# A change to a kernel

A Trainium2 kernel in Tile. Each change is traced through the code before it is run; then its result is given, and at the end why.

## The inputs

From the reference program:

~~~python
D_MODEL = 1024
BATCH = 1
SEQ = 256
DEPTH = 2
N_A_LAYERS = DEPTH // 2
N_B_LAYERS = DEPTH - N_A_LAYERS
D_FF = 256 * ((8 * D_MODEL // 3 + 255) // 256)
CONV_WIDTH = 3
HEAD_DIM = 64
N_HEADS = D_MODEL // (2 * HEAD_DIM)
Q_BLOCK = 128
EPS = 1e-6
LAMBDA_STD = 0.1
DEPTH_2 = 1
A_HEADS = 4
A_DK = 128
A_DV = 128
A_CHUNK = 64
A_QK_W = A_HEADS * A_DK
A_V_W = A_HEADS * A_DV
B_HEADS = 8
B_KV_GROUPS = 2
B_HPG = B_HEADS // B_KV_GROUPS
B_HEAD_DIM = 64
B_Q_W = B_HEADS * B_HEAD_DIM
B_KV_W = B_KV_GROUPS * B_HEAD_DIM
CMP_LEN = 32
CMP_STRIDE = 16
CMP_HIDDEN = 256
SEL_LEN = 64
SEL_TOPK = 16
WINDOW = 512
FORCE_SCORE = 1e4
NEG = -1e30
ROPE_THETA = 500000.0
ROT_DIM = B_HEAD_DIM // 4
D_FF_2 = 4 * D_MODEL
IN_SIZES = [A_QK_W, A_QK_W, A_V_W, A_V_W,
            B_Q_W, 6 * B_KV_W, 3 * B_HEADS,
            2 * D_MODEL]
N_IN = int(sum(IN_SIZES))
SPLIT_POINTS = [int(v) for v in np.cumsum(IN_SIZES)[:-1]]
_drawn_inputs = setup_inputs
def setup_inputs(seed=0):
    out = dict(first_inputs(seed))
    for name, value in second_inputs(seed + 1).items():
        if name != "x":
            out[name + "_2"] = value
    return out
def setup_inputs(seed=0):
    import zlib
    import numpy as np
    out = dict(_drawn_inputs(seed))
    spreads = {}
    factors = {'g_kv': 3.3,
     'g_subln': 4.71,
     'norm1_g_2': 7.3,
     'lb_param_2': 4.169,
     'hgrn_norm_g_2': 8.0,
     'cmp_pe_k_2': 23.133,
     'cmp_pe_v_2': 50.597,
     'cmp_w1_k_2': 3.743,
     'cmp_w2_k_2': 3.594,
     'norm2_g_2': 16.845,
     'final_g_2': 7.725}
    for name, (base, spread) in spreads.items():
        noise = np.random.default_rng([zlib.crc32(name.encode()), seed]).standard_normal(out[name].shape)
        drawn = base * np.exp(spread * noise) if base else spread * noise
        out[name] = __import__('jax').numpy.asarray(drawn.astype(out[name].dtype))
    for name, factor in factors.items():
        out[name] = (out[name] * factor).astype(out[name].dtype)
    return out
~~~

## The kernel

This version passes the check below. Parts that the changes do not touch are left out, as marked.

~~~python
import math
from contextlib import ExitStack, contextmanager
import numpy as np
import concourse.bass as bass
import concourse.tile as tile
from concourse import mybir
from concourse._compat import with_exitstack
F32 = mybir.dt.float32
F32R = mybir.dt.float32r
BF16 = mybir.dt.bfloat16
I32 = mybir.dt.int32
U8 = mybir.dt.uint8
AF = mybir.ActivationFunctionType
OP = mybir.AluOpType
AX = mybir.AxisListType
P = 128
T = 256
D = 1024
KD = D // P
FT = 22
FT2 = 32
LAG = 8
HB = 13
EPS = 1e-6
NEG = -1e30
LAMBDA_INIT = 0.8 - 0.6 * math.exp(-0.3)
MAGIC = 1.5 * 2.0 ** 23
PI_F = 3.1415925
GELU_C = math.sqrt(2.0 / math.pi)
C_ID, C_NEG, C_TRI, C_UP, C_IND, C_CADD, C_CBIN, C_FREQ, C_HH = 0, 128, 256, 384, 512, 514, 546, 578, 586
C_WC, C_SUB, C_NG, C_PE, C_W2K, C_W2V, C_LAM, C_N = 598, 622, 624, 752, 784, 1040, 1168, 1424
def _two_pi_parts():
    rest, parts = 2.0 * math.pi, []
    for _ in range(3):
        e = 2.0 ** (math.floor(math.log2(rest)) - 7)
        parts.append(math.floor(rest / e) * e)
        rest -= parts[-1]
    return parts + [rest]
TWO_PI_PARTS = _two_pi_parts()
# ... lines 40 to 48 left out
    for tb in range(2):
# ... lines 50 to 55 left out
def _plan():
    chunks = []
    pos = {"w": 0, "kv": 0}
    def add(n, w=1024, src="w", side=False):
        for _ in range(n // 2):
            chunks.append((src, pos[src], w, side))
            pos[src] += 1
    def ffn(nf, per, nq=2):
        add(4 * nq, side=True)
        add(LAG * per - 4 * nq)
        for f in range(LAG, nf, 2):
            add(2 * per)
            add(2)
        add(LAG)
    ffn(FT, 2, 1)
    add(8, side=True)
# ... lines 72 to 80 left out
    add(4, w=792, src="kv")
    add(4)
    add(4, w=792, src="kv")
# ... lines 84 to 91 left out
    def __init__(self, c, h, l):
        self.c, self.h, self.l = c, h, l
class Stream:
    RAW = 3
    SLOTS = 10
# ... lines 97 to 101 left out
        self.chunks, _ = _plan()
# ... lines 103 to 110 left out
    def load(self, fine=0):
        while self.loaded < (fine or self.n) and self.loaded < self.RAW + self.n_lo // 2:
            c = self.loaded
            src, i, w, _ = self.chunks[c]
            t = self.raw_pool.tile([P, 2, 1024], F32, name=f"raw{c}", tag="raw")
            ap = self.srcs[src][i]
            if fine:
                for k in range(2):
                    self.nc.sync.dma_start(t[:, k, :w], ap[:, k])
            else:
                self.nc.sync.dma_start(t[:, :, :w], ap)
            self.raw[c] = t
            self.loaded += 1
    def views(self, i, part):
        c, s = divmod(i, 2)
        _, _, w, side = self.chunks[c]
        r, d = self.raw[c], self.parts[i][part]
        if not side:
            return r[:, s, :w], d[:, :w]
        return (r[:, :, s * 512:s * 512 + 512].rearrange("p s (k c) -> p s k c", k=4),
                d.rearrange("p (k s c) -> p s k c", k=4, s=2))
    def hi(self):
        i = self.n_hi
        if i >= 2 * self.n or (i >= self.SLOTS and i - self.SLOTS not in self.free):
            return False
        self.load()
        if i // 2 not in self.raw:
            return False
        self.parts[i] = tuple(self.hl_pool.tile([P, 1024], F32R, name=f"{t}{i}", tag=t) for t in ("wh", "wl"))
        r, h = self.views(i, 0)
        self.nc.scalar.activation(h, r, AF.Copy)
        self.n_hi += 1
        return True
    def lo(self):
        i = self.n_lo
        if i >= self.n_hi:
            return False
        r, h = self.views(i, 0)
        _, l = self.views(i, 1)
        self.nc.vector.tensor_tensor(l, r, h.bitcast(F32), op=OP.subtract)
        self.n_lo += 1
        self.load()
        return True
    def pump(self, n=1):
        for _ in range(n):
            self.hi()
            self.lo()
    def take(self, n=1):
        out = []
        for c in range(self.taken, self.taken + n):
            while self.n_lo < 2 * c + 2:
                k = self.n_lo
                self.pump()
                assert self.n_lo > k, c
            (h0, l0), (h1, l1) = self.parts[2 * c], self.parts[2 * c + 1]
            out.append(Chunk(c, (h0, h1), (l0, l1)))
        self.taken += n
        return out
    def done(self, ch, s=None):
        for k in (0, 1) if s is None else (s,):
            self.free.add(2 * ch.c + k)
@with_exitstack
def tile_model(ctx: ExitStack, tc: tile.TileContext, w, wkv, x_in, gains, cst_in, pos_in, lbp, out):
    nc = tc.nc
    pool = ctx.enter_context(tc.tile_pool(name="sb", bufs=1))
    raw_pool = ctx.enter_context(tc.tile_pool(name="raw", bufs=Stream.RAW))
    hl_pool = ctx.enter_context(tc.tile_pool(name="hl", bufs=Stream.SLOTS))
    psum = ctx.enter_context(tc.tile_pool(name="ps", bufs=2, space=bass.MemoryType.PSUM))
    uid = [0]
    def sb(shape, tag, dt=F32, bufs=1):
        uid[0] += 1
        return pool.tile(shape, dt, name=f"{tag}_{uid[0]}", tag=tag, bufs=bufs)
    def ps(tag, n=512):
        uid[0] += 1
        return psum.tile([P, n], F32, name=f"{tag}_{uid[0]}", tag=tag)
    def bcast(src, off, n):
        return bass.AP(tensor=src.tensor, offset=src.offset + off, ap=[[0, P], [1, n]])
    st = Stream(nc, raw_pool, hl_pool, {"w": w, "kv": wkv})
    g0 = sb([1, D], "gain", bufs=2)
    nc.gpsimd.dma_start(g0, gains[0:1, :])
    x = sb([P, 2, D], "x")
    nc.sync.dma_start(x[:, 0], x_in[0:P, :])
    cst = sb([P, C_LAM], "cst")
    nc.scalar.dma_start(cst[:, :P], cst_in[:, :P])
    ident = cst[:, C_ID:C_ID + P]
    ones = sb([1, P], "ct")
    nc.vector.memset(ones, 1.0)
    half = sb([P, 8], "half")
    nc.vector.memset(half, -0.5)
    warm = sb([P, 1], "warm")
    nc.scalar.activation(warm, half[:, :1], AF.Silu)
    wc = cst[:, C_WC:C_WC + 24].rearrange("p (k j) -> p k j", j=3)
    def gain_load(i):
        g = sb([P, D], "gain", bufs=2)
        nc.sync.dma_start(g, bcast(gains, i * D, D))
        return g
    def rsqrt(ss, n, tag):
        k = ss.shape[-1]
        v = sb([P, k], tag + "v", bufs=2)
        r = sb([P, k], tag + "r", bufs=2)
        nc.vector.tensor_scalar(v, ss, 1.0 / n, EPS, op0=OP.mult, op1=OP.add)
        nc.gpsimd.tensor_tensor(r, v, half[:, :k], op=OP.pow)
        return r
    class Bound:
        def __init__(self, gpost, mul, gpre, kind="xt"):
            self.ids = (gpost, gpre)
            self.mul = mul
            self.kind = kind
            self.g = [None, None]
            self.xn = {}
            self.ss = {}
            self.v = {}
            self.t = {}
            self.r = {}
            self.xt = None
        def pre(self, n):
            return self.g[1][:, n * 512:(n + 1) * 512]
        def prep(self):
            for i in range(2):
                self.prep1(i)
        def prep1(self, i):
            if self.ids[i] is not None and self.g[i] is None:
                self.g[i] = gain_load(self.ids[i])
        def square(self, src, n, key):
            if n == 0:
                self.ss[key] = sb([P, 2], "ss", bufs=2)
            junk = sb([P, 512], "junk", BF16)
            nc.scalar.activation(junk, src, AF.Square, accum_out=self.ss[key][:, n:n + 1])
        def root(self, key, n):
            ss = self.ss[key]
            if n == 0:
                self.v[key] = sb([P, 2], "ssv", bufs=2)
                nc.vector.tensor_scalar(self.v[key][:, 0:1], ss[:, 0:1], 1.0 / D, EPS, op0=OP.mult, op1=OP.add)
                return
            v = self.v[key]
            nc.vector.scalar_tensor_tensor(v[:, 1:2], ss[:, 1:2], 1.0 / D, v[:, 0:1], op0=OP.mult, op1=OP.add)
            self.r[key] = sb([P, 1], "ssr", bufs=2)
            nc.gpsimd.tensor_tensor(self.r[key], v[:, 1:2], half[:, :1], op=OP.pow)
        def c1(self, tb, acc, n):
            c = slice(n * 512, (n + 1) * 512)
            if self.ids[0] is None:
                nc.vector.tensor_tensor(x[:, tb, c], acc, x[:, tb, c], op=OP.add)
                self.square(x[:, tb, c], n, tb)
            else:
                if n == 0:
                    self.t[tb] = sb([P, D], "tmp", bufs=2)
                self.square(acc, n, tb)
                nc.vector.scalar_tensor_tensor(self.t[tb][:, c], acc, self.mul, self.g[0][:, c], op0=OP.mult, op1=OP.mult)
            if n:
                self.root(tb, 0)
                self.root(tb, 1)
        def c2(self, tb):
            if self.ids[0] is None:
                return
            r = self.r[tb]
            for n in range(2):
                c = slice(n * 512, (n + 1) * 512)
                nc.vector.scalar_tensor_tensor(x[:, tb, c], self.t[tb][:, c], r, x[:, tb, c], op0=OP.mult, op1=OP.add)
                self.square(x[:, tb, c], n, tb)
        def c0(self, tb):
            ss = sb([P, 2], "ss", bufs=2)
            v = sb([P, 2], "ssv", bufs=2)
            junk = sb([P, D], "junk", BF16)
            nc.scalar.activation(junk, x[:, tb], AF.Square, accum_out=ss[:, 0:1])
            nc.vector.tensor_scalar(v[:, 0:1], ss[:, 0:1], 1.0 / D, EPS, op0=OP.mult, op1=OP.add)
            self.r[tb] = sb([P, 1], "ssr", bufs=2)
            nc.gpsimd.tensor_tensor(self.r[tb], v[:, 0:1], half[:, :1], op=OP.pow)
        def gain(self, tb, n):
            c = slice(n * 512, (n + 1) * 512)
            nc.vector.tensor_tensor(self.xn[tb][:, c], x[:, tb, c], self.pre(n), op=OP.mult)
        def scale(self, tb, n):
            c = slice(n * 512, (n + 1) * 512)
            nc.vector.tensor_scalar(self.xn[tb][:, c], self.xn[tb][:, c], self.r[tb], None, op0=OP.mult)
        def c3a(self, tb):
            self.xn[tb] = sb([P, D], "tmp", bufs=2)
            for n in range(2):
                self.gain(tb, n)
                if self.ids[0] is not None:
                    self.root(tb, n)
        def c3b(self, tb):
            self.scale(tb, 0)
            self.scale(tb, 1)
        def c3(self, tb):
            self.c3a(tb)
            self.c3b(tb)
        def fill(self, tb):
            if self.kind is None:
                return
            if tb == 0:
                self.xt = XT(self.kind)
            self.xt.fill(tb, self.xn[tb])
    class XT:
        def __init__(self, kind):
            if kind == "xt":
                self.h = sb([P, KD, T], "xth", F32R)
                self.l = sb([P, KD, T], "xtl", F32R)
                self.tiles = None
            else:
                self.tiles = [(htile(), htile()) for _ in range(KD // 2)]
        def H(self, k, tb=None):
            v = self.h[:, k] if self.tiles is None else self.tiles[k // 2][0][:, k % 2]
            return v if tb is None else v[:, tb * P:(tb + 1) * P]
        def L(self, k, tb=None):
            v = self.l[:, k] if self.tiles is None else self.tiles[k // 2][1][:, k % 2]
            return v if tb is None else v[:, tb * P:(tb + 1) * P]
        def fill(self, tb, xn):
            cs = slice(tb * P, (tb + 1) * P)
            for hf in range(2):
                pt = ps("tr")
                for j in range(4):
                    k = hf * 4 + j
                    nc.tensor.transpose(pt[:, j * P:(j + 1) * P], xn[:, k * P:(k + 1) * P], ident)
                if self.tiles is None:
                    ks = slice(hf * 4, hf * 4 + 4)
                    v = pt.rearrange("p (k t) -> p k t", k=4)
                    nc.scalar.activation(self.h[:, ks, cs], v, AF.Copy)
                    nc.vector.tensor_tensor(self.l[:, ks, cs], v, self.h[:, ks, cs].bitcast(F32), op=OP.subtract)
                else:
                    for j in range(2):
                        h, l = (t[:, :, cs] for t in self.tiles[hf * 2 + j])
                        v = pt[:, j * 2 * P:(j + 1) * 2 * P].rearrange("p (k t) -> p k t", k=2)
                        nc.scalar.activation(h, v, AF.Copy)
                        nc.vector.tensor_tensor(l, v, h.bitcast(F32), op=OP.subtract)
    def mm(o, a, b, start, stop):
        nc.tensor.matmul(o, lhsT=a, rhs=b, start=start, stop=stop)
    def ws_piece(o, ch, s, xt, ks=range(KD)):
        ks = list(ks)
        wh, wl = ch.h[s], ch.l[s]
        for i, k in enumerate(ks):
            c = slice(k * P, (k + 1) * P)
            mm(o, wh[:, c], xt.H(k), i == 0, False)
            mm(o, wh[:, c], xt.L(k), False, False)
            mm(o, wl[:, c], xt.H(k), False, i == len(ks) - 1)
    def xs_mm(o, ah, al, bh, bl, start, stop):
        mm(o, ah, bh, start, False)
        mm(o, al, bh, False, False)
        mm(o, ah, bl, False, stop)
    def row(acc, tb, n, h, ch, s, start, stop):
        t = slice(tb * P, (tb + 1) * P)
        c = slice(n * 512, (n + 1) * 512)
        xs_mm(acc(tb, n), h[0][:, t], h[1][:, t], ch.h[s][:, c], ch.l[s][:, c], start, stop)
    def new_acc():
        t = [ps("acc", D).rearrange("p (t c) -> p t c", t=2) for _ in range(2)]
        return lambda tb, n: t[n][:, tb]
    last = {}
    def split(dst, src):
        last["act"] = nc.scalar.activation(dst[:, 0], src, AF.Copy).ins
        last["dve"] = nc.vector.tensor_tensor(dst[:, 1], src, dst[:, 0].bitcast(F32), op=OP.subtract).ins
    class Order:
        def __init__(self):
            self.at = 0
            self.prev = {}
        def mark(self, keep):
            traced = nc.cur_bb.bb.instructions
            for i in traced[self.at:]:
                if i.engine not in (nc.tensor.engine, nc.scalar.engine, nc.vector.engine, nc.gpsimd.engine):
                    continue
                if keep and i.engine in self.prev:
                    tc.add_manual_dep(
                        i, self.prev[i.engine],
                        mybir.DependencyInfo(mybir.DependencyClass.NoSync, mybir.DependencyReason.DATA),
                        reason="ordered")
                self.prev[i.engine] = i.name
            self.at = len(traced)
    order = Order()
    @contextmanager
    def ordered():
        order.mark(False)
        yield
        order.mark(True)
    def later(f):
        with tc.issue_after(last["act"]), tc.issue_after(last["dve"]):
            f()
    def htile():
        return sb([P, 2, T], "h", F32R, bufs=HB)
    def stage_ab(bd, evac, nq=2):
        xt = bd.xt
        chunks = st.take(2 * nq)
# ... lines 389 to 391 left out
                    o = ps("mm")
# ... lines 393 to 408 left out
    def silu_tok(stg):
        def f(q, tb, o):
            v = o.rearrange("p (f s t) -> p f s t", f=2, s=2)
            h = sb([P, 2, P], "h", F32, bufs=HB)
            ev = sb([P, D], "ev", bufs=2)
            s_ = ev[:, :T].rearrange("p (f t) -> p f t", f=2)
            nc.scalar.activation(s_, v[:, :, 0], AF.Silu)
            nc.vector.tensor_tensor(h, s_, v[:, :, 1], op=OP.mult)
            stg[q, tb] = h
        return f
    def relu_tok(stg):
        def f(q, tb, o):
            h = sb([P, 4, P], "h", F32, bufs=HB)
            ev = sb([P, D], "ev", bufs=2)
            nc.scalar.activation(ev[:, :512], o, AF.Relu)
            nc.vector.scalar_tensor_tensor(h.rearrange("p f t -> p (f t)"), o, 0.0, ev[:, :512], op0=OP.max, op1=OP.mult)
            stg[q, tb] = h
        return f
    def copy_tok(stg):
        def f(q, tb, o):
            h = sb([P, 4, P], "h", F32, bufs=HB)
            nc.scalar.activation(h.rearrange("p f t -> p (f t)"), o, AF.Copy)
            stg[q, tb] = h
        return f
    def ab_T(stg, per_q, f0, n=2):
        o = ps("tr").rearrange("p (s t) -> p s t", s=2)
        for i in range(n):
            q, j = divmod(f0 + i, per_q)
            for tb in range(2):
                nc.tensor.transpose(o[:, i, tb * P:(tb + 1) * P], stg[q, tb][:, j], ident)
        return o
    def ffn_evac(o):
        ev = sb([P, 4, T], "ev", bufs=2)
        s, hf = ev[:, 0], ev[:, 1]
        nc.scalar.activation(s, o[:, 0], AF.Silu)
        nc.vector.tensor_tensor(hf, s, o[:, 1], op=OP.mult)
        h = htile()
        split(h, hf)
        return h[:, 0], h[:, 1]
    def relu_evac(o):
        o = o[:, 0]
        ev = sb([P, 4, T], "ev", bufs=2)
        s, hf = ev[:, 0], ev[:, 1]
        nc.scalar.activation(s, o, AF.Relu)
        nc.vector.scalar_tensor_tensor(hf, o, 0.0, s, op0=OP.max, op1=OP.mult)
        h = htile()
        split(h, hf)
        return h[:, 0], h[:, 1]
    class Tail:
        def __init__(self, hs, chunks, acc, first, bd):
            self.hs, self.chunks, self.acc, self.first, self.bd = hs, chunks, acc, first, bd
            self.n = len(hs)
        def row(self, tb, i):
            last = i == self.n - 1
            for n in range(2):
                row(self.acc, tb, n, self.hs[i], self.chunks[i // 2], i % 2, self.first and i == 0, last)
                if last:
                    self.bd.c1(tb, self.acc(tb, n), n)
            if tb:
                st.done(self.chunks[i // 2], i % 2)
        def lead(self):
            with ordered():
                for i in range(self.n - 1):
                    self.row(0, i)
                    st.pump()
        def close(self, at=None, ahead=0):
            bd, n = self.bd, self.n
            at = n - 1 if at is None else at
            with ordered():
                for i in range(at, n):
                    self.row(0, i)
                rows = list(range(ahead, n - 1))
                for i in rows[:2]:
                    self.row(1, i)
                st.hi()
                bd.c2(0)
                bd.c3a(0)
                st.hi()
                st.lo()
                bd.c3b(0)
                for i in rows[2:4]:
                    self.row(1, i)
                    st.hi()
                    st.lo()
                for i in rows[4:]:
                    self.row(1, i)
                    st.hi()
                st.lo()
                bd.fill(0)
                self.row(1, n - 1)
                st.hi()
                st.lo()
                bd.c2(1)
                bd.c3a(1)
                st.lo()
                bd.c3b(1)
                while st.lo():
                    pass
    def tail(hs, chunks, acc, first, bd):
        t = Tail(hs, chunks, acc, first, bd)
        t.lead()
        t.close()
    def ffn(bd, nf, per, out_bd, hooks, nq=2):
        stg = {}
        stage_ab(bd, (silu_tok if per == 2 else relu_tok)(stg), nq)
        xt = bd.xt
        evac = ffn_evac if per == 2 else relu_evac
        acc = new_acc()
        na = 4 * nq // per
        pq = 4 // per
        hs = [None] * nf
        late = list(range(0, na, 2))
        def ab_pair(f0):
            o = ab_T(stg, pq, f0)
            for i in range(2):
                h = htile()
                split(h, o[:, i])
                hs[f0 + i] = (h[:, 0], h[:, 1])
# ... lines 527 to 529 left out
                o = ps("mm").rearrange("p (s t) -> p s t", s=2)
# ... lines 531 to 556 left out
        tail(hs[nf - LAG:], st.take(LAG // 2), acc, False, out_bd)
    def conv(bd, out_bd):
        stg = {}
        stage_ab(bd, copy_tok(stg))
# ... lines 561 to 568 left out
                    o = got[n] = ps("mm").rearrange("p (s t) -> p s t", s=2)
# ... lines 570 to 597 left out
        acc = new_acc()
        tail(zs, st.take(4), acc, True, out_bd)
    def section(o, xt, tb, chunks, n, at=None):
        for k in range(KD):
            if at and k in at:
                at[k]()
            ch = chunks[k // 4]
            c = slice((k % 2) * n, (k % 2 + 1) * n)
            s = (k // 2) % 2
            xs_mm(o[:, :n], xt.H(k, tb), xt.L(k, tb), ch.h[s][:, c], ch.l[s][:, c], k == 0, k == KD - 1)
    def finish(chunks, n=2):
        for ch in chunks:
            st.done(ch)
            st.pump(n)
    b0 = Bound(None, 1.0, None)
    st.load(1)
    nc.sync.dma_start(x[:, 1], x_in[P:, :])
    st.load()
    g0b = [ps("acc", D)[:, :512] for _ in range(2)]
    for n in range(2):
        mm(g0b[n], ones, g0[:, n * 512:(n + 1) * 512], True, True)
    b0.pre = lambda n: g0b[n]
    with ordered():
        b0.c0(0)
        b0.c3(0)
        st.pump(1)
        st.pump(1)
        b0.c0(1)
# ... lines 626 to 628 left out
    def small_constants():
# ... lines 630 to 634 left out
        lam_p = sb([P, 2, 64], "opair", bufs=2)
        lam_in = sb([P, 256], "junk")
        nc.scalar.dma_start(lam_in, cst_in[:, C_LAM:])
        lam_v = lam_in.rearrange("p (a b d) -> p a b d", a=2, b=2)
        nc.vector.tensor_tensor(lam_p, lam_v[:, :, 0], lam_v[:, :, 1], op=OP.mult)
        nc.vector.tensor_reduce(lam_s, lam_p, axis=AX.X, op=OP.add)
# ... lines 641 to 649 left out
        for tb in range(2):
# ... lines 651 to 658 left out
        nc.scalar.activation(cos, ang, AF.Sin, scale=0.5)
# ... lines 660 to 667 left out
    negm = cst[:, C_NEG:C_NEG + P]
# ... lines 669 to 677 left out
    def kv_gain():
        kvb.prep1(1)
    def kv_pre():
        with ordered():
            for tb in range(2):
                kvb.c0(tb)
                kvb.c3(tb)
    def kv_fill():
        for tb in range(2):
            kvb.fill(tb)
# ... lines 688 to 691 left out
    def v_part(s, tb):
        if tb == 0:
            vch[s] = st.take(2)
        o = ps("mm")
        section(o, kvt, tb, vch[s], 512)
        nc.scalar.activation(v[:, tb, s * 512:(s + 1) * 512], o, AF.Copy)
        if tb:
            finish(vch[s])
# ... lines 700 to 705 left out
    def att_kq(h):
        ch = st.take()[0]
        o = ps("mm").rearrange("p (s t) -> p s t", s=2)
        ws_piece(o[:, 0], ch, 0, kvt)
        st.pump(1)
        ws_piece(o[:, 1], ch, 1, qx)
        st.done(ch)
        kq = sb([P, 2, T], "opair", bufs=2)
        nc.scalar.activation(kq[:, 0], o[:, 0], AF.Copy)
        nc.scalar.activation(kq[:, 1], o[:, 1], AF.Copy, scale=0.125)
        st.pump(1)
        return kq
    def att_scores(h, kq):
        sc = ps("acc", D).rearrange("p (c k) -> p c k", c=2)
        for c in range(2):
            r = slice(c * 64, c * 64 + 64)
            mm(sc[:, c, 0:256], kq[r, 1, P:], kq[r, 0], True, True)
            mm(sc[:, c, 256:384], kq[r, 1, :P], kq[r, 0, :P], True, True)
        return sc
    def att_soft(h, sc):
        ev = sb([P, D], "ev", bufs=2)
        dg = sc[:, :, 128:384].rearrange("p c (a k) -> p c a k", a=2)
        nc.vector.tensor_tensor(dg, dg, negm[:, None, None, :].to_broadcast([P, 2, 2, P]), op=OP.add)
        nm = sb([P, 4], "nm", bufs=2)
        p = ev[:, :768].rearrange("p (c k) -> p c k", c=2)
        sm = sb([P, 4], "sm", bufs=2)
        spans = (slice(0, 256), slice(256, 384))
        for i, sp in enumerate(spans):
            nc.vector.tensor_reduce(nm[:, 2 * i:2 * i + 2], sc[:, :, sp], axis=AX.X, op=OP.max, negate=True)
        for i, sp in enumerate(spans):
            for c in range(2):
                q = 2 * i + c
                nc.scalar.activation(p[:, c, sp], sc[:, c, sp], AF.Exp, bias=nm[:, q:q + 1], accum_out=sm[:, q:q + 1])
        r = sb([P, 4], "smr", bufs=2)
        nc.vector.reciprocal(r, sm)
        rl = sb([P, 4], "rl", bufs=2)
        nc.vector.tensor_scalar(rl, r, neglam, None, op0=OP.mult)
        at = sb([P, D], "tmp", bufs=2)
        for i, sp in enumerate(spans):
            nc.vector.tensor_scalar(p[:, 1, sp], p[:, 1, sp], rl[:, 2 * i + 1:2 * i + 2], None, op0=OP.mult)
            nc.vector.scalar_tensor_tensor(at[:, sp], p[:, 0, sp], r[:, 2 * i:2 * i + 1], p[:, 1, sp],
                                           op0=OP.mult, op1=OP.add)
        return at
    def att_T(h):
        pt = ps("tr")
        a = aa[h]
        for j in range(3):
            nc.tensor.transpose(pt[:, j * P:(j + 1) * P], a[:, j * P:(j + 1) * P], ident)
        nc.scalar.activation(a[:, 384:768], pt[:, :384], AF.Copy)
    def att_av(h):
        aT = aa[h][:, 384:768]
        o = ps("tr")
        hc = slice(h * P, (h + 1) * P)
        mm(o[:, 0:P], aT[:, 256:], v[:, 0, hc], True, True)
        mm(o[:, P:2 * P], aT[:, 0:P], v[:, 0, hc], True, False)
        mm(o[:, P:2 * P], aT[:, P:2 * P], v[:, 1, hc], False, True)
        i = h % 2 * 2
        ss = sb([P, 2], "oss", bufs=2)
        junk = sb([P, T], "junk", BF16)
# ... lines 765 to 771 left out
    def att_out(pr):
        hh, ll = htile(), htile()
        oxb[pr] = (hh, ll)
        op = opairs[pr]
        pt = ps("tr")
        for j in range(4):
            nc.tensor.transpose(pt[:, j * P:(j + 1) * P], op[:, j], ident)
        vv = pt.rearrange("p (h t) -> p h t", h=2)
        nc.scalar.activation(hh, vv, AF.Copy, scale=gsub_s)
        nc.vector.scalar_tensor_tensor(ll, vv, gsub_s, hh.bitcast(F32), op0=OP.mult, op1=OP.subtract)
    b5 = Bound(9, 1.0, 10)
    aa = {}
    for h in range(8):
        if h in (5, 6):
            v_part(1, h - 5)
        kq = att_kq(h)
        if h == 7:
            att_out(0)
            att_out(1)
            b5.prep()
        if h >= 2:
            att_T(h - 2)
        sc = att_scores(h, kq)
        if h >= 2:
            att_av(h - 2)
        aa[h] = att_soft(h, sc)
    acc0 = [ps("mm") for _ in range(2)]
    acc1 = []
    def acc(tb, n):
        if tb and not acc1:
            acc1.extend(ps("acc", D)[:, :512] for _ in range(2))
        return (acc0, acc1)[tb][n]
    wo = Tail([None] * KD, st.take(4), acc, True, b5)
    def outs(pr):
        for k in (2 * pr, 2 * pr + 1):
            wo.hs[k] = tuple(t[:, k % 2] for t in oxb[pr])
    outs(0)
    outs(1)
    with ordered():
        wo.row(0, 0)
        wo.row(0, 1)
        att_T(6)
        wo.row(0, 2)
        att_av(6)
        wo.row(0, 3)
        att_T(7)
        wo.row(1, 0)
        st.pump()
        att_av(7)
# ... lines 821 to 835 left out
    hv = lambda t: t.rearrange("p (h c) -> p h c", h=4)
# ... lines 837 to 843 left out
        m = sb([P, 4] + shape[1:], "junk")
# ... lines 845 to 852 left out
    def proj(dst, tb, chs, n, at=None):
        o = ps("mm")
        section(o, xt, tb, chs, n, at)
        nc.scalar.activation(dst, o[:, :n], AF.Copy)
    ch_1 = st.take(2)
    ch_q = st.take(2)
    for tb in range(2):
# ... lines 860 to 866 left out
    for tb in range(2):
# ... lines 868 to 873 left out
    def dup_T(tb, starts):
        du = sb([P, 4, 2, 64], "opair", bufs=2)
        for i, h in enumerate(starts):
            nc.vector.tensor_copy(du[:, 2 * i:2 * i + 2], hd[:, tb, h:h + 2, None, :].to_broadcast([P, 2, 2, 64]))
        pt = ps("tr")
        for j in range(4):
            nc.tensor.transpose(pt[:, j * P:(j + 1) * P], du[:, j].rearrange("p a d -> p (a d)"), ident)
        return hv(pt)
    for tb in range(2):
        cs = slice(tb * P, (tb + 1) * P)
        nc.scalar.activation(cT[:, :, cs], dup_T(tb, (8, 10)), AF.Copy)
    for tb in range(2):
# ... lines 886 to 894 left out
    for tb in range(2):
# ... lines 896 to 915 left out
    for tb in range(2):
# ... lines 917 to 923 left out
    glb = sb([P, 3, 2, 60], "junk")
    CM = 66
    def cmp_hidden(s):
        o = ps("mm")
# ... lines 928 to 947 left out
    def cmp_gelu():
        nc.vector.tensor_tensor(gl[1], gl[0], gl[0], op=OP.mult)
        nc.vector.tensor_scalar(gl[1], gl[1], 0.044715, 1.0, op0=OP.mult, op1=OP.add)
        nc.vector.tensor_tensor(gl[1], gl[1], gl[0], op=OP.mult)
        nc.scalar.activation(gl[2], gl[1], AF.Tanh, scale=GELU_C)
        nc.vector.tensor_scalar(gl[2], gl[2], 0.5, 0.5, op0=OP.mult, op1=OP.add)
        nc.vector.tensor_tensor(gl[0], gl[0], gl[2], op=OP.mult)
        ge = gl[0].rearrange("p (s m g n) -> p s m g n", s=2, m=2, g=2)
        nc.gpsimd.memset(gpad, 0.0)
        for hh in range(4):
            nc.vector.tensor_copy(gpad[:, :, :, hh, 0:15], ge[:, 1])
# ... lines 959 to 992 left out
        nc.vector.tensor_reduce(mx, t_, axis=AX.X, op=OP.max)
# ... lines 994 to 997 left out
    def cmp_T(tb, g):
        pt = ps("tr")
        nc.tensor.transpose(pt[:, :P], pcs[(2 * tb + g) % 2].rearrange("p h c -> p (h c)"), ident)
        t_ = sb([P, P], "pcT", bufs=2)
        nc.scalar.activation(t_, pt[:, :P], AF.Copy)
        pcT[tb, g] = t_
    def weight(co, tb, h, n, b0_, b1_):
        nc.vector.tensor_scalar(co, ssum[:, tb, h:h + n, b0_:b1_], 1e-30, None, op0=OP.max)
        nc.vector.reciprocal(co, co)
        gv = gates[:, tb].rearrange("p (h b) -> p h b", b=3)[:, h:h + n, b0_:b1_]
        nc.vector.tensor_tensor(co, co, gv, op=OP.mult)
    def cmp_av(tb, g):
        o = ps("tr")
        mm(o[:, :T], pcT[tb, g], vc[:, g], True, True)
        co = sb([P, 4, 1], "coc", bufs=2)
        weight(co, tb, 4 * g, 4, 0, 1)
        t_ = sb([P, 4, 64], "ct", bufs=1)
        nc.vector.tensor_tensor(t_, o[:, :T].rearrange("p (h d) -> p h d", h=4), co.to_broadcast([P, 4, 64]), op=OP.mult)
        y = yb[tb][:, T * g:T * g + T].rearrange("p (h d) -> p h d", h=4)
        nc.vector.tensor_tensor(y, y, t_, op=OP.add)
    pp, pT, avp = {}, {}, {}
    def nsa_scores(i):
        tb, h = divmod(i, 8)
        g = h // 4
        nk = (tb + 1) * P
        r = slice((h % 2) * 64, (h % 2) * 64 + 64)
        cs = slice(tb * P, (tb + 1) * P)
        sc = ps("acc", D).rearrange("p (b c) -> p b c", b=2)
        for b_ in range(2):
            mm(sc[:, b_, :nk], qkT(h // 2)[r, cs], qkT(4 + 2 * b_ + g)[r, :nk], True, True)
        return sc
    def nsa_soft(i, sc):
        tb, h = divmod(i, 8)
        nk = (tb + 1) * P
        dg = sc[:, :, nk - P:nk]
        nc.vector.tensor_tensor(dg, dg, negm[:, None, :].to_broadcast([P, 2, P]), op=OP.add)
        nm = sb([P, 2], "nnm", bufs=2)
        nc.vector.tensor_reduce(nm, sc[:, :, :nk], axis=AX.X, op=OP.max, negate=True)
        p = sb([P, 2, T], "h", bufs=HB)
        for b_ in range(2):
            nc.scalar.activation(p[:, b_, :nk], sc[:, b_, :nk], AF.Exp, bias=nm[:, b_:b_ + 1],
                                 accum_out=ssum[:, tb, h, 1 + b_:2 + b_])
        pp[i] = p
    def nsa_T(i):
        tb, h = divmod(i, 8)
        nb = tb + 1
        pt = ps("tr")
        for b_ in range(2):
            for kb in range(nb):
                j = b_ * nb + kb
                nc.tensor.transpose(pt[:, j * P:(j + 1) * P], pp[i][:, b_, kb * P:(kb + 1) * P], ident)
        t_ = sb([P, 512], "h", bufs=HB)
        nc.scalar.activation(t_[:, :2 * nb * P], pt[:, :2 * nb * P], AF.Copy)
        pT[i] = t_
    def nsa_av(i):
        tb, h = divmod(i, 8)
# ... lines 1054 to 1075 left out
        def part(tb, dst=dst, box=box):
            if tb == 0:
                box["c"] = st.take(2)
            proj(dst[:, tb], tb, box["c"], 512)
            if tb:
                finish(box["c"])
            else:
                st.pump(2)
        fill += [lambda part=part: part(0), lambda part=part: part(1)]
    at_ = {}
    def at(i, f, *a):
        at_.setdefault(i, []).append((f, a))
# ... lines 1088 to 1092 left out
        tb, g = divmod(n, 2)
# ... lines 1094 to 1111 left out
    mgs = []
# ... lines 1113 to 1115 left out
        o = ps("mm").rearrange("p (s t) -> p s t", s=2)
# ... lines 1117 to 1130 left out
    mx = sb([P, 512], "junk")
# ... lines 1132 to 1134 left out
    mx = sb([P, 512], "junk")
# ... lines 1136 to 1140 left out
    for tb in range(2):
# ... lines 1142 to 1145 left out
    qdT, kdT, am, ot = (sb([P, 4, P], "h", bufs=HB) for _ in range(4))
    nc.gpsimd.memset(am, 0.0)
    qz = sb([P, 4, 2, P], "ev", bufs=2)
    nc.gpsimd.memset(qz, 0.0)
    ss_ = sb([P, 2, 4, P], "ev", bufs=2)
    S = [ss_[:, 0], ss_[:, 1]]
    dec = sb([P, 2, 4, 2], "dec")
    tri = cst[:, C_TRI:C_TRI + P]
    up = cst[:, C_UP:C_UP + P]
    ind = cst[:, C_IND:C_IND + 2]
    kvp = {}
    def hg_sums(tb):
        o = ps("tr")
        mm(o, tri, af[:, tb], True, True)
        o2 = ps("tr")
        mm(o2, up, af[:, tb], True, True)
        od = ps("acc", D)
        for h in range(4):
            mm(od[:, 2 * h:2 * h + 2], af[:, tb, h * P:(h + 1) * P], ind, True, True)
        nc.scalar.activation(eb, o, AF.Exp)
        nc.scalar.activation(enb, o, AF.Exp, scale=-1.0)
        nc.scalar.activation(erem, o2, AF.Exp)
        nc.scalar.activation(dec[:, tb], od[:, :8].rearrange("p (h c) -> p h c", h=4), AF.Exp)
        nc.vector.tensor_tensor(aq[:, tb], aq[:, tb], eb, op=OP.mult)
        nc.vector.tensor_tensor(enb, kk[:, tb], enb, op=OP.mult)
        nc.vector.tensor_tensor(kk[:, tb], kk[:, tb], erem, op=OP.mult)
    def hg_T(tb):
        for src, dst in ((aq[:, tb], qdT), (enb, kdT)):
            pt = ps("tr")
            for h in range(4):
                nc.tensor.transpose(pt[:, h * P:(h + 1) * P], src[:, h * P:(h + 1) * P], ident)
            nc.scalar.activation(dst, hv(pt), AF.Copy)
            if dst is qdT:
                nc.scalar.activation(qz[:, :, 0, 0:64], hv(pt)[:, :, 0:64], AF.Copy)
                nc.scalar.activation(qz[:, :, 1, 64:], hv(pt)[:, :, 64:], AF.Copy)
    def hg_attn(tb):
        o = hv(ps("tr"))
        for h in range(4):
            mm(o[:, h], kdT[:, h], qdT[:, h], True, True)
        nc.vector.copy_predicated(am, trim, o)
        for c in range(2 - tb):
            o = hv(ps("acc", D)[:, :512])
            r = slice(c * 64, c * 64 + 64)
            for h in range(4):
                mm(o[:, h], kk[r, tb, h * P:(h + 1) * P], av_[r, tb, h * P:(h + 1) * P], True, True)
            kvp[2 * tb + c] = o
    def hg_state(n_):
        sn = S[(n_ + 1) % 2]
        if n_ == 0:
            nc.scalar.activation(sn, kvp[0], AF.Copy)
        else:
            tb, c = divmod(n_, 2)
            for h in range(4):
                nc.vector.scalar_tensor_tensor(sn[:, h], S[n_ % 2][:, h], dec[:, tb, h, c:c + 1], kvp[n_][:, h],
                                               op0=OP.mult, op1=OP.add)
    def hg_out(tb):
        oo = hv(ps("tr"))
        for h in range(4):
            mm(oo[:, h], am[:, h], av_[:, tb, h * P:(h + 1) * P], True, False)
            if tb:
                mm(oo[:, h], qz[:, h, 0], S[0][:, h], False, False)
            mm(oo[:, h], qz[:, h, 1], S[1][:, h], False, True)
        sq = sb([P, 4, P], "junk")
        nc.scalar.activation(sq, oo, AF.Square)
        ssq = sb([P, 4], "hss", bufs=2)
        nc.vector.tensor_reduce(ssq, sq, axis=AX.X, op=OP.add)
# ... lines 1212 to 1219 left out
    for tb in range(2):
# ... lines 1221 to 1234 left out
    class YX:
        def __init__(self, h, l, off):
            self.h, self.l, self.off = h, l, off
        def H(self, k):
            return self.h[:, k - self.off]
        def L(self, k):
            return self.l[:, k - self.off]
    def y_T(th, tl, tb, src):
        cs = slice(tb * P, (tb + 1) * P)
        pt = ps("tr")
        for j in range(4):
            nc.tensor.transpose(pt[:, j * P:(j + 1) * P], src[:, j * P:(j + 1) * P], ident)
        vv = hv(pt)
        nc.scalar.activation(th[:, :, cs], vv, AF.Copy)
        nc.vector.tensor_tensor(tl[:, :, cs], vv, th[:, :, cs].bitcast(F32), op=OP.subtract)
    yb_h, yb_l = (sb([P, 4, T], "tmp", F32R, bufs=2) for _ in range(2))
    for tb in range(2):
        y_T(yb_h, yb_l, tb, yb[tb])
    while len(mgs) < KD:
        mg_piece()
    for g_ in mgs:
        nc.scalar.activation(g_, g_, AF.Sigmoid)
    brs = st.take(4)
    ya_h, ya_l = sb([P, KD, T], "xth", F32R)[:, :4], sb([P, KD, T], "xtl", F32R)[:, :4]
    ob = [ps("acc", D).rearrange("p (m t) -> p m t", m=4) for _ in range(2)]
    for m in range(KD):
        ws_piece(ob[m // 4][:, m % 4], brs[m // 2], m % 2, YX(yb_h, yb_l, 4), range(4, 8))
        nc.vector.tensor_tensor(mgs[m][:, 1], mgs[m][:, 1], ob[m // 4][:, m % 4], op=OP.mult)
    ms = []
    for m in range(KD):
        o = ps("mm")[:, :T]
        if m == 0:
            for tb in range(2):
                y_T(ya_h, ya_l, tb, ag[:, tb])
        ws_piece(o, brs[m // 2], m % 2, YX(ya_h, ya_l, 0), range(0, 4))
        if m % 2:
            st.done(brs[m // 2])
            st.pump(2)
        ev = sb([P, 4, T], "ev", bufs=2)
        nc.vector.tensor_tensor(ev[:, 0], mgs[m][:, 0], o, op=OP.mult)
        nc.vector.tensor_tensor(ev[:, 2], ev[:, 0], mgs[m][:, 1], op=OP.add)
        h = htile()
        split(h, ev[:, 2])
        ms.append((h[:, 0], h[:, 1]))
    b7.prep()
    acc = new_acc()
    tail(ms, st.take(4), acc, True, b7)
    class Final(Bound):
        def c1(self, tb, acc, n):
            Bound.c1(self, tb, acc, n)
            if n == 0:
                self.t[tb] = sb([P, D], "tmp", bufs=2)
                nc.vector.tensor_tensor(self.t[tb][:, :512], x[:, tb, :512], self.pre(0), op=OP.mult)
        def c3a(self, tb):
            pass
        def c3b(self, tb):
            o, r = self.t[tb], self.r[tb]
            nc.scalar.activation(o[:, :512], o[:, :512], AF.Copy, scale=r)
            nc.vector.scalar_tensor_tensor(o[:, 512:], x[:, tb, 512:], r, self.pre(1), op0=OP.mult, op1=OP.mult)
            nc.scalar.dma_start(out[0, tb * P:(tb + 1) * P, :512], o[:, :512])
            nc.sync.dma_start(out[0, tb * P:(tb + 1) * P, 512:], o[:, 512:])
    b8 = Final(None, 1.0, 15, None)
    ffn(b7, FT2, 1, b8, {20: b8.prep})
_OUT = ((1, T, D), "float32")
def _pack(v):
    f = np.float32
    _, nchunks = _plan()
    w = np.empty((nchunks, P, 2, 1024), f)
    pos = 0
    def put(a):
        nonlocal pos
        w[pos // 2:(pos + len(a)) // 2] = a.reshape(-1, 2, P, 1024).transpose(0, 2, 1, 3)
        pos += len(a)
    def cols(a):
        k, n = a.shape
        return a.reshape(k // P, P, n // P, P).transpose(2, 1, 0, 3).reshape(n // P, P, k)
    def rows(a):
        return a.reshape(a.shape[0] // P, P, a.shape[1])
    def sect(a):
        n = a.shape[1]
        return a.reshape(4, 2, P, n).transpose(0, 2, 1, 3).reshape(4, P, 2 * n)
    def ffn(ups, down):
        nf = ups[0].shape[1] // P
        u = np.stack([cols(a) for a in ups], 1)
        dn = rows(down)
        put(u[:LAG].reshape(-1, P, 1024))
        for i in range(LAG, nf, 2):
            put(u[i:i + 2].reshape(-1, P, 1024))
            put(dn[i - LAG:i - LAG + 2])
        put(dn[nf - LAG:])
    def glu(l, j):
        ffn([v["w_ffn_gate"][l, j], v["w_ffn_up"][l, j]], v["w_ffn_down"][l, j])
# ... lines 1327 to 1334 left out
    kq = np.stack([cols(kv[:, :1024]), cols(v["w_q"][0])], 1).reshape(16, P, 1024)
# ... lines 1336 to 1358 left out
    def const(at, a):
        cst[:, at:at + a.shape[-1]] = a
# ... lines 1361 to 1381 left out
def kernel(**inputs):
# ... lines 1383 to 1387 left out
    for name, a in arrays.items():
        feeds[f"in_{name}_dram"] = a
        args.append(nc.dram_tensor(f"in_{name}_dram", a.shape, mybir.dt.from_np(a.dtype), kind="ExternalInput").ap())
    args.append(nc.dram_tensor("out_0_dram", _OUT[0], mybir.dt.from_np(np.dtype(_OUT[1])), kind="ExternalOutput").ap())
# ... lines 1392 to 1396 left out
~~~

## The check

Each version is built for the chip and then run in the instruction-level simulator with its race detector on. The run must end, and the outputs must be finite and agree with the reference within bounds. A version can fail by a data race, a semaphore race, a deadlock, NaN or inf, wrong values, a read of memory that it has not written, or a refusal by the build. The simulator fills memory that was never written with NaN and refuses most reads of bytes that still belong to an earlier tile. Tile gives a tile its slot at its first write; tiles of one tag take their slots in the order in which the code first writes them, while other ready work may be reordered; a deadlock over slots is found when the kernel is built.

## Change 1, to the kernel above

~~~diff
--- before.py
+++ after.py
@@ -22,6 +22,7 @@
 LAG = 8
 HB = 13
 EPS = 1e-6
+SQ = 1.0 / math.sqrt(D)
 NEG = -1e30
 LAMBDA_INIT = 0.8 - 0.6 * math.exp(-0.3)
 MAGIC = 1.5 * 2.0 ** 23
@@ -180,9 +181,9 @@
     def sb(shape, tag, dt=F32, bufs=1):
         uid[0] += 1
         return pool.tile(shape, dt, name=f"{tag}_{uid[0]}", tag=tag, bufs=bufs)
-    def ps(tag, n=512):
+    def ps(tag):
         uid[0] += 1
-        return psum.tile([P, n], F32, name=f"{tag}_{uid[0]}", tag=tag)
+        return psum.tile([P, 512], F32, name=f"{tag}_{uid[0]}", tag=tag, bufs=4 if tag == "acc" else 2)
     def bcast(src, off, n):
         return bass.AP(tensor=src.tensor, offset=src.offset + off, ap=[[0, P], [1, n]])
     st = Stream(nc, raw_pool, hl_pool, {"w": w, "kv": wkv})
@@ -235,17 +236,15 @@
             if n == 0:
                 self.ss[key] = sb([P, 2], "ss", bufs=2)
             junk = sb([P, 512], "junk", BF16)
-            nc.scalar.activation(junk, src, AF.Square, accum_out=self.ss[key][:, n:n + 1])
+            nc.scalar.activation(junk, src, AF.Square, scale=SQ, accum_out=self.ss[key][:, n:n + 1])
         def root(self, key, n):
             ss = self.ss[key]
             if n == 0:
-                self.v[key] = sb([P, 2], "ssv", bufs=2)
-                nc.vector.tensor_scalar(self.v[key][:, 0:1], ss[:, 0:1], 1.0 / D, EPS, op0=OP.mult, op1=OP.add)
+                self.v[key] = sb([P, 1], "ssv", bufs=2)
+                nc.vector.tensor_scalar(self.v[key], ss[:, 0:1], EPS, None, op0=OP.add)
                 return
-            v = self.v[key]
-            nc.vector.scalar_tensor_tensor(v[:, 1:2], ss[:, 1:2], 1.0 / D, v[:, 0:1], op0=OP.mult, op1=OP.add)
             self.r[key] = sb([P, 1], "ssr", bufs=2)
-            nc.gpsimd.tensor_tensor(self.r[key], v[:, 1:2], half[:, :1], op=OP.pow)
+            nc.gpsimd.tensor_scalar(self.r[key], ss[:, 1:2], self.v[key], -0.5, op0=OP.add, op1=OP.pow)
         def c1(self, tb, acc, n):
             c = slice(n * 512, (n + 1) * 512)
             if self.ids[0] is None:
@@ -256,9 +255,7 @@
                     self.t[tb] = sb([P, D], "tmp", bufs=2)
                 self.square(acc, n, tb)
                 nc.vector.scalar_tensor_tensor(self.t[tb][:, c], acc, self.mul, self.g[0][:, c], op0=OP.mult, op1=OP.mult)
-            if n:
-                self.root(tb, 0)
-                self.root(tb, 1)
+            self.root(tb, n)
         def c2(self, tb):
             if self.ids[0] is None:
                 return
@@ -268,13 +265,11 @@
                 nc.vector.scalar_tensor_tensor(x[:, tb, c], self.t[tb][:, c], r, x[:, tb, c], op0=OP.mult, op1=OP.add)
                 self.square(x[:, tb, c], n, tb)
         def c0(self, tb):
-            ss = sb([P, 2], "ss", bufs=2)
-            v = sb([P, 2], "ssv", bufs=2)
+            ss = sb([P, 1], "ss0", bufs=2)
             junk = sb([P, D], "junk", BF16)
-            nc.scalar.activation(junk, x[:, tb], AF.Square, accum_out=ss[:, 0:1])
-            nc.vector.tensor_scalar(v[:, 0:1], ss[:, 0:1], 1.0 / D, EPS, op0=OP.mult, op1=OP.add)
+            nc.scalar.activation(junk, x[:, tb], AF.Square, scale=SQ, accum_out=ss)
             self.r[tb] = sb([P, 1], "ssr", bufs=2)
-            nc.gpsimd.tensor_tensor(self.r[tb], v[:, 0:1], half[:, :1], op=OP.pow)
+            nc.gpsimd.tensor_scalar(self.r[tb], ss, EPS, -0.5, op0=OP.add, op1=OP.pow)
         def gain(self, tb, n):
             c = slice(n * 512, (n + 1) * 512)
             nc.vector.tensor_tensor(self.xn[tb][:, c], x[:, tb, c], self.pre(n), op=OP.mult)
@@ -350,8 +345,8 @@
         c = slice(n * 512, (n + 1) * 512)
         xs_mm(acc(tb, n), h[0][:, t], h[1][:, t], ch.h[s][:, c], ch.l[s][:, c], start, stop)
     def new_acc():
-        t = [ps("acc", D).rearrange("p (t c) -> p t c", t=2) for _ in range(2)]
-        return lambda tb, n: t[n][:, tb]
+        t = [ps("acc") for _ in range(4)]
+        return lambda tb, n: t[2 * tb + n]
     last = {}
     def split(dst, src):
         last["act"] = nc.scalar.activation(dst[:, 0], src, AF.Copy).ins
@@ -474,33 +469,30 @@
         def close(self, at=None, ahead=0):
             bd, n = self.bd, self.n
             at = n - 1 if at is None else at
+            rows = list(range(ahead, n))
             with ordered():
                 for i in range(at, n):
                     self.row(0, i)
-                rows = list(range(ahead, n - 1))
-                for i in rows[:2]:
-                    self.row(1, i)
+                self.row(1, rows[0])
                 st.hi()
                 bd.c2(0)
                 bd.c3a(0)
-                st.hi()
+                bd.c3b(0)
+                for i in rows[1:5]:
+                    self.row(1, i)
+                    if i < rows[4]:
+                        st.hi()
                 st.lo()
-                bd.c3b(0)
-                for i in rows[2:4]:
-                    self.row(1, i)
-                    st.hi()
-                    st.lo()
-                for i in rows[4:]:
-                    self.row(1, i)
-                    st.hi()
                 st.lo()
                 bd.fill(0)
+                for i in rows[5:-1]:
+                    st.hi()
+                    self.row(1, i)
+                st.lo()
+                st.lo()
                 self.row(1, n - 1)
-                st.hi()
-                st.lo()
                 bd.c2(1)
                 bd.c3a(1)
-                st.lo()
                 bd.c3b(1)
                 while st.lo():
                     pass
@@ -613,7 +605,7 @@
     st.load(1)
     nc.sync.dma_start(x[:, 1], x_in[P:, :])
     st.load()
-    g0b = [ps("acc", D)[:, :512] for _ in range(2)]
+    g0b = [ps("acc") for _ in range(2)]
     for n in range(2):
         mm(g0b[n], ones, g0[:, n * 512:(n + 1) * 512], True, True)
     b0.pre = lambda n: g0b[n]
@@ -716,26 +708,29 @@
         st.pump(1)
         return kq
     def att_scores(h, kq):
-        sc = ps("acc", D).rearrange("p (c k) -> p c k", c=2)
-        for c in range(2):
-            r = slice(c * 64, c * 64 + 64)
-            mm(sc[:, c, 0:256], kq[r, 1, P:], kq[r, 0], True, True)
-            mm(sc[:, c, 256:384], kq[r, 1, :P], kq[r, 0, :P], True, True)
+        sc = []
+        for qs, ks in ((slice(P, T), slice(0, T)), (slice(0, P), slice(0, P))):
+            o = ps("acc")[:, :2 * ks.stop].rearrange("p (c k) -> p c k", c=2)
+            for c in range(2):
+                r = slice(c * 64, c * 64 + 64)
+                mm(o[:, c], kq[r, 1, qs], kq[r, 0, ks], True, True)
+            sc.append(o)
         return sc
     def att_soft(h, sc):
         ev = sb([P, D], "ev", bufs=2)
-        dg = sc[:, :, 128:384].rearrange("p c (a k) -> p c a k", a=2)
-        nc.vector.tensor_tensor(dg, dg, negm[:, None, None, :].to_broadcast([P, 2, 2, P]), op=OP.add)
+        for o in sc:
+            dg = o[:, :, -P:]
+            nc.vector.tensor_tensor(dg, dg, negm[:, None, :].to_broadcast([P, 2, P]), op=OP.add)
         nm = sb([P, 4], "nm", bufs=2)
         p = ev[:, :768].rearrange("p (c k) -> p c k", c=2)
         sm = sb([P, 4], "sm", bufs=2)
         spans = (slice(0, 256), slice(256, 384))
-        for i, sp in enumerate(spans):
-            nc.vector.tensor_reduce(nm[:, 2 * i:2 * i + 2], sc[:, :, sp], axis=AX.X, op=OP.max, negate=True)
+        for i in range(2):
+            nc.vector.tensor_reduce(nm[:, 2 * i:2 * i + 2], sc[i], axis=AX.X, op=OP.max, negate=True)
         for i, sp in enumerate(spans):
             for c in range(2):
                 q = 2 * i + c
-                nc.scalar.activation(p[:, c, sp], sc[:, c, sp], AF.Exp, bias=nm[:, q:q + 1], accum_out=sm[:, q:q + 1])
+                nc.scalar.activation(p[:, c, sp], sc[i][:, c], AF.Exp, bias=nm[:, q:q + 1], accum_out=sm[:, q:q + 1])
         r = sb([P, 4], "smr", bufs=2)
         nc.vector.reciprocal(r, sm)
         rl = sb([P, 4], "rl", bufs=2)
@@ -799,7 +794,7 @@
     acc1 = []
     def acc(tb, n):
         if tb and not acc1:
-            acc1.extend(ps("acc", D)[:, :512] for _ in range(2))
+            acc1.extend(ps("acc") for _ in range(2))
         return (acc0, acc1)[tb][n]
     wo = Tail([None] * KD, st.take(4), acc, True, b5)
     def outs(pr):
@@ -1022,7 +1017,7 @@
         nk = (tb + 1) * P
         r = slice((h % 2) * 64, (h % 2) * 64 + 64)
         cs = slice(tb * P, (tb + 1) * P)
-        sc = ps("acc", D).rearrange("p (b c) -> p b c", b=2)
+        sc = ps("acc").rearrange("p (b c) -> p b c", b=2)
         for b_ in range(2):
             mm(sc[:, b_, :nk], qkT(h // 2)[r, cs], qkT(4 + 2 * b_ + g)[r, :nk], True, True)
         return sc
@@ -1159,7 +1154,7 @@
         mm(o, tri, af[:, tb], True, True)
         o2 = ps("tr")
         mm(o2, up, af[:, tb], True, True)
-        od = ps("acc", D)
+        od = ps("acc")
         for h in range(4):
             mm(od[:, 2 * h:2 * h + 2], af[:, tb, h * P:(h + 1) * P], ind, True, True)
         nc.scalar.activation(eb, o, AF.Exp)
@@ -1184,7 +1179,7 @@
             mm(o[:, h], kdT[:, h], qdT[:, h], True, True)
         nc.vector.copy_predicated(am, trim, o)
         for c in range(2 - tb):
-            o = hv(ps("acc", D)[:, :512])
+            o = hv(ps("acc"))
             r = slice(c * 64, c * 64 + 64)
             for h in range(4):
                 mm(o[:, h], kk[r, tb, h * P:(h + 1) * P], av_[r, tb, h * P:(h + 1) * P], True, True)
@@ -1256,10 +1251,10 @@
         nc.scalar.activation(g_, g_, AF.Sigmoid)
     brs = st.take(4)
     ya_h, ya_l = sb([P, KD, T], "xth", F32R)[:, :4], sb([P, KD, T], "xtl", F32R)[:, :4]
-    ob = [ps("acc", D).rearrange("p (m t) -> p m t", m=4) for _ in range(2)]
+    ob = [ps("acc").rearrange("p (m t) -> p m t", m=2) for _ in range(4)]
     for m in range(KD):
-        ws_piece(ob[m // 4][:, m % 4], brs[m // 2], m % 2, YX(yb_h, yb_l, 4), range(4, 8))
-        nc.vector.tensor_tensor(mgs[m][:, 1], mgs[m][:, 1], ob[m // 4][:, m % 4], op=OP.mult)
+        ws_piece(ob[m // 2][:, m % 2], brs[m // 2], m % 2, YX(yb_h, yb_l, 4), range(4, 8))
+        nc.vector.tensor_tensor(mgs[m][:, 1], mgs[m][:, 1], ob[m // 2][:, m % 2], op=OP.mult)
     ms = []
     for m in range(KD):
         o = ps("mm")[:, :T]
~~~

### Trace

1. Hunks in order.
 - `SQ = 1.0 / math.sqrt(D)` is new.
 - `ps` drops its width. Every PSUM tile is now [128, 512] F32, and tag "acc" has 4 slots instead of 2.
 - `square` gains `scale=SQ`.
 - `root` shrinks `ssv` to [P, 1] and ends in a GpSimd `tensor_scalar`.
 - `c1` calls `self.root(tb, n)` on each trip.
 - `c0` uses a [P, 1] tag "ss0" and a GpSimd `tensor_scalar`.
 - `new_acc` makes four tiles indexed `2 * tb + n`.
 - `close` reorders rows, `hi`, `lo`, `c3b` and `fill`.
 - `g0b` uses two single-bank tiles.
 - `att_scores` and `att_soft` move from one tile with c as the outer 512-column half to one tile per query block, holding both c.
 - `acc1`, `nsa_scores`, `od`, `kvp` and `ob` use single-bank tiles.

2. PSUM space. A [128, 512] F32 tile is 2 KiB per partition, one bank. Tags "tr" 2, "mm" 2 and "acc" 4 give 8 banks. Earlier "acc" was 2 tiles of 4 KiB, also 4 banks. The pool fits exactly.

3. Norm arithmetic. Is the mean still right? D = 1024, so SQ = 1/32, exact. Square of x/32 summed over 512 columns is half of the mean of squares. `root(key, 0)` stores ss0 + EPS, and `root(key, 1)` computes (ss1 + v) to the power -0.5. That equals (mean + EPS) to -0.5. `c0` does the same over 1024 columns. The values agree with the old ones.

4. Operands of the new GpSimd instruction. `ss[:, 1:2]`, `self.v[key]` and `self.r[key]` are all SBUF F32, 128 partitions. One scalar is a [P, 1] pointer and the other an immediate. GpSimd touches no PSUM here. The old code already ran `OP.pow` on GpSimd as `tensor_tensor`; the Trainium skill does not say whether `tensor_scalar` with pow is accepted there, so a small doubt stays.

5. Who writes what `root` reads? In `c1`, n = 0: `square` allocates `ss` and writes column 0, then `root(tb, 0)` reads column 0. n = 1: `square` writes column 1, then `root(tb, 1)` reads column 1 and v. In `c2`, n = 0 allocates a fresh `ss` before writing and both columns are written before `c3a` calls `root(tb, n)`. Every byte is written first.

6. `new_acc`. With n and tb in {0, 1}, indices are 0, 1, 2, 3. Row block 0 first writes t[0], t[1]; row block 1 later writes t[2], t[3]. Allocation and first-write order match.

7. `close` with n = 8, ahead = 0: rows = 0..7. `row(1, 0)`; then rows 1 to 4, with `hi` after 1, 2, 3; `fill(0)`; rows 5 and 6; finally row 7. Each row of block 1 appears once and row 7 carries `stop`. Could `hi` wait on a slot whose readers come later in the ordered streams? `hi` returns False unless `i - self.SLOTS` is in `free`, and `done` runs after the code of that slot's last row, so the wait points backwards. `load` likewise needs `n_lo` to have advanced. For the `wo` tail, the value of `ahead` is in lines left out; `rows[4]` needs at least five rows, which cannot be checked.

8. Tag "tmp" in `close`. `t[0]` takes slot 0, `xn[0]` slot 1, `t[1]` slot 0 again after `c2(0)` last read `t[0]`, and `xn[1]` slot 1 after `fill(0)`. `fill(0)` precedes `row(1, n - 1)` in the code, so no cycle forms. For Final, `c3a` is empty and `c3b` uses `self.t`, set in `c1`.

9. `att_scores`. Trip one: qs = 128..256, ks = 0..256, so `ps("acc")[:, :512]` viewed as c = 2, k = 256. For c = 0, `r = slice(0, 64)` and the output is columns 0..255. For c = 1, `r = slice(64, 128)` and the output is columns 256..511. Both outputs are in one 2 KiB bank and all four quadrants. Trip two: ks = 0..128, outputs at columns 0..127 and 128..255, again one bank.

10. Do the two groups spoil each other's bits? Each is a single matmul with start and stop True, and `first_mm` clears bits, not data. The numbers survive that rule.

11. Do the two matmuls run at the same time? Each contracts over 64 partitions: one starts at SBUF partition 0, the other at 64. The tensor engine page of the Trainium skill takes the row tile from the operands' start partition and says that matmuls on distinct row groups run concurrently, starting about 4 ns apart. So c = 0 is row tile 0 and c = 1 is row tile 64.

12. What orders them? They are consecutive on TensorE, with `mm(o[:, c], kq[r, 1, qs], kq[r, 0, ks], True, True)` and no access by another engine between. Two TensorE instructions on one tile get queue order only, which is not enough across row tiles. The PSUM page states that different row tiles may not access the same bank at once, that software must synchronise them, and that such writes into one bank × quadrant collide; disjoint columns do not help. In the old code `sc[:, c]` with 512 columns per c put c = 0 in one bank and c = 1 in the other. The change removed precisely that separation. The pair is met in head 0, in both query blocks, and in all eight heads.

13. Do the other re-cut tiles share this? `nsa_scores`: `r` depends on `h % 2`, constant across `b_`, so both matmuls use one row tile; another h gets another "acc" tile, whose reuse waits for readers. `hg_attn`: `r` depends on c, but each c allocates its own `hv(ps("acc"))`. `ob`: `ws_piece` contracts over 128 partitions, and two m per bank was already so. `g0b`: one matmul per tile at partition 0. These close.

14. `att_soft`. `o[:, :, -P:]` is columns 128..255 of the first block and 0..127 of the second, the same diagonal blocks as before; reductions write `nm[:, 0:2]` and `nm[:, 2:4]`, matching q = 2i + c. Sound.

15. Weighing. The row-tile conflict in `att_scores` is plain in the printed code and arises in every head. The unseen `ahead` and the GpSimd pow form are only doubts. The forecast is an unordered pair of TensorE writes, c = 0 and c = 1, in one PSUM bank, reported as a bank conflict.

Verdict before the run: it fails with a data race (chance of passing: 7 in 100).

### Result

The version was refused by the build.

~~~text
AssertionError: tensor_scalar on nc.gpsimd: op0=add and op1=pow must each be one of bypass, add, subtract, mult, max, min, is_equal, is_gt, is_ge, is_le, is_lt, the Pool engine's TENSOR_SCALAR op set (neuron-cc: NCC_IXCG966 "Instruction engine check failed (Pool)"; a bit-vector op pair is a Vector-engine-only form there, NCC_IBIR766). not_equal and the bit-vector ops run on nc.vector.tensor_scalar; divide, pow, mod and abs_max on neither engine's tensor_scalar
  line 1388, in kernel: tile_model(tc, *args)
  line 613, in tile_model: b0.c0(0)
  line 272, in c0: nc.gpsimd.tensor_scalar(self.r[tb], ss, EPS, -0.5, op0=OP.add, op1=OP.pow)
~~~

## Trying a fix

The build refuses `nc.gpsimd.tensor_scalar` with op0=add and op1=pow: the Pool set for that instruction lacks pow, and the vector engine's form lacks it too. The message stops at line 272, where `c0`, called from line 613, computes `(ss + EPS)` to the power -0.5. The change put that call in place of `tensor_tensor` with `half`; `root` has the same slip in its n = 1 branch. This repair splits the pair: add first, then raise by `tensor_tensor`, the form the passing kernel built. The add goes on VectorE, where the earlier code had it. The refusal also hid the fault of step 12: row tiles 0 and 64 write one bank in `att_scores`. One single-bank tile per `c` separates them and keeps the four-slot layout.

~~~diff
--- before.py
+++ after.py
@@ -241,9 +241,11 @@
             ss = self.ss[key]
             if n == 0:
-                self.v[key] = sb([P, 1], "ssv", bufs=2)
-                nc.vector.tensor_scalar(self.v[key], ss[:, 0:1], EPS, None, op0=OP.add)
+                self.v[key] = sb([P, 2], "ssv", bufs=2)
+                nc.vector.tensor_scalar(self.v[key][:, 0:1], ss[:, 0:1], EPS, None, op0=OP.add)
                 return
+            v = self.v[key]
+            nc.vector.tensor_tensor(v[:, 1:2], ss[:, 1:2], v[:, 0:1], op=OP.add)
             self.r[key] = sb([P, 1], "ssr", bufs=2)
-            nc.gpsimd.tensor_scalar(self.r[key], ss[:, 1:2], self.v[key], -0.5, op0=OP.add, op1=OP.pow)
+            nc.gpsimd.tensor_tensor(self.r[key], v[:, 1:2], half[:, :1], op=OP.pow)
         def c1(self, tb, acc, n):
             c = slice(n * 512, (n + 1) * 512)
@@ -270,5 +272,7 @@
             nc.scalar.activation(junk, x[:, tb], AF.Square, scale=SQ, accum_out=ss)
             self.r[tb] = sb([P, 1], "ssr", bufs=2)
-            nc.gpsimd.tensor_scalar(self.r[tb], ss, EPS, -0.5, op0=OP.add, op1=OP.pow)
+            v = sb([P, 2], "ssv", bufs=2)
+            nc.vector.tensor_scalar(v[:, 0:1], ss, EPS, None, op0=OP.add)
+            nc.gpsimd.tensor_tensor(self.r[tb], v[:, 0:1], half[:, :1], op=OP.pow)
         def gain(self, tb, n):
             c = slice(n * 512, (n + 1) * 512)
@@ -709,16 +713,14 @@
         return kq
     def att_scores(h, kq):
-        sc = []
-        for qs, ks in ((slice(P, T), slice(0, T)), (slice(0, P), slice(0, P))):
-            o = ps("acc")[:, :2 * ks.stop].rearrange("p (c k) -> p c k", c=2)
-            for c in range(2):
-                r = slice(c * 64, c * 64 + 64)
-                mm(o[:, c], kq[r, 1, qs], kq[r, 0, ks], True, True)
-            sc.append(o)
+        sc = [ps("acc")[:, :384] for _ in range(2)]
+        for c, o in enumerate(sc):
+            r = slice(c * 64, c * 64 + 64)
+            mm(o[:, 0:256], kq[r, 1, P:], kq[r, 0], True, True)
+            mm(o[:, 256:384], kq[r, 1, :P], kq[r, 0, :P], True, True)
         return sc
     def att_soft(h, sc):
         ev = sb([P, D], "ev", bufs=2)
         for o in sc:
-            dg = o[:, :, -P:]
+            dg = o[:, 128:384].rearrange("p (a k) -> p a k", a=2)
             nc.vector.tensor_tensor(dg, dg, negm[:, None, :].to_broadcast([P, 2, P]), op=OP.add)
         nm = sb([P, 4], "nm", bufs=2)
@@ -726,10 +728,12 @@
         sm = sb([P, 4], "sm", bufs=2)
         spans = (slice(0, 256), slice(256, 384))
-        for i in range(2):
-            nc.vector.tensor_reduce(nm[:, 2 * i:2 * i + 2], sc[i], axis=AX.X, op=OP.max, negate=True)
         for i, sp in enumerate(spans):
             for c in range(2):
                 q = 2 * i + c
-                nc.scalar.activation(p[:, c, sp], sc[i][:, c], AF.Exp, bias=nm[:, q:q + 1], accum_out=sm[:, q:q + 1])
+                nc.vector.tensor_reduce(nm[:, q:q + 1], sc[c][:, sp], axis=AX.X, op=OP.max, negate=True)
+        for i, sp in enumerate(spans):
+            for c in range(2):
+                q = 2 * i + c
+                nc.scalar.activation(p[:, c, sp], sc[c][:, sp], AF.Exp, bias=nm[:, q:q + 1], accum_out=sm[:, q:q + 1])
         r = sb([P, 4], "smr", bufs=2)
         nc.vector.reciprocal(r, sm)
~~~

No printed GpSimd `tensor_scalar` with pow remains, and the arithmetic is the same. `att_scores` still takes two of the four "acc" slots per head, now with one row tile per bank, and `nm` keeps the index 2i + c. PSUM stays at 8 banks; "ssv" returns to its old width. The new risk is small. What may still show is the reordered `close`, whose `ahead` for the `wo` tail is not printed: fewer than six rows would repeat or miss one. Chance of passing: 80 in 100.

The patched version passed the check.

The pass confirms that the build accepts the split form and the race detector reports nothing; the patched version was not run on a chip. The patch cures the refusal for the check, giving up the fused Pool instruction and the tile per query block. The regrouping was not tested alone. "would repeat or miss one" is wrong in part: five rows, or one alone, repeat `row(1, 7)`, while two to four make `rows[4]` raise an index error, and none at all makes `rows[0]` raise it.

## Why change 1 failed

The rule that decides is the build's own: both ops of a GpSimd `tensor_scalar` must be in Pool's TENSOR_SCALAR op set, whatever memory and shapes the operands have. `root` was not reached, and the same rule refuses its form.

Before the change, VectorE scaled and added, and `nc.gpsimd.tensor_tensor(..., half[:, :1], op=OP.pow)` took the exponent from a tile of -0.5. That kept `pow` out of `tensor_scalar`.

On a chip. The build refuses this version, so no program exists and nothing reaches a chip.

The trace in hindsight. Step 4 went wrong. It asked whether "`tensor_scalar` with pow is accepted there", left "a small doubt", and step 15 ranked it below a fault that needs a built program. The printed code gave a hint: it keeps a whole tile, `half`, of -0.5 so that `pow` can be a `tensor_tensor`, and does the scale and add separately on VectorE. Acceptance of `pow` in one form shows nothing for the other. Step 4 also says one scalar is a pointer; that holds in `root`, while `c0` passes two immediates.

Step 3 calls each half's sum "half of the mean of squares"; it is that half's contribution to the mean.

Step 7 asks for "at least five rows". With exactly five, `rows[1:5]` already holds row 7, and `self.row(1, n - 1)` runs it again, so six are needed.

Steps 11 and 12 name a row-tile conflict in `att_scores`. The build ended before that code, so it was never run. The PSUM page's rule supports the suspicion. The patched version does not have it, since `sc = [ps("acc")[:, :384] for _ in range(2)]` gives each c its own tile, but its pass does not show that the check would have reported the conflict.

To carry over. When a change puts a `tensor_scalar` on GpSimd, check each of op0 and op1 against Pool's TENSOR_SCALAR op set, which lacks `pow`, and rank such a build refusal ahead of any fault that needs a built program.
